# A change to a kernel

A Trainium2 kernel in Tile. Each change is traced through the code before it is run; then its result is given, and at the end why.

## The inputs

From the reference program:

~~~python
D_MODEL = 1024
BATCH = 1
SEQ = 1024
DEPTH = 1
D_MIX = D_MODEL
POOL_WIDTH = D_MIX // 4
POOL_WINDOWS = (2, 4, 8, 16)
N_POOL_GROUPS = len(POOL_WINDOWS)
POOL_GROUP_DIM = POOL_WIDTH // N_POOL_GROUPS
SSD_WIDTH = D_MIX - POOL_WIDTH
SSD_HEAD_DIM = 64
SSD_HEADS = SSD_WIDTH // SSD_HEAD_DIM
SSD_GROUPS = 4
SSD_HEADS_PER_GROUP = SSD_HEADS // SSD_GROUPS
SSD_STATE = 128
SSD_CONV = 4
SSD_CHUNK = 128
SSD_CONV_DIM = SSD_WIDTH + 2 * SSD_GROUPS * SSD_STATE
IN_PROJ_DIM = POOL_WIDTH + SSD_WIDTH + SSD_CONV_DIM + SSD_HEADS
N_EXPERT_GROUPS = 4
EXPERTS_PER_GROUP = 8
N_EXPERTS = N_EXPERT_GROUPS * EXPERTS_PER_GROUP
TOP_K = 2
EXPERT_FF = 512
MOE_BLOCK = 128
NORM_EPS = 1e-6
N_MIXERS = 4
HEAD_DIM = 64
N_Q_HEADS = D_MODEL // HEAD_DIM
N_KV_HEADS = 4
GQA_GROUP = N_Q_HEADS // N_KV_HEADS
ATTN_Q_DIM = N_Q_HEADS * HEAD_DIM
ATTN_KV_DIM = N_KV_HEADS * HEAD_DIM
ATTN_IN_DIM = ATTN_Q_DIM + 2 * ATTN_KV_DIM
SWA_WINDOW = 128
SWA_BLOCK = 128
MOBA_BLOCK = 256
def setup_inputs(seed=0):
    out = dict(first_inputs(seed))
    for name, value in second_inputs(seed + 1).items():
        if name != "x":
            out[name + "_2"] = value
    return out
def setup_inputs(seed=0):
    import zlib
    import numpy as np
    out = dict(_drawn_inputs(seed))
    spreads = {}
    factors = {'b_group': 6.06,
     'b_router': 4.984,
     'norm_mix_2': 5.799,
     'norm_ffn_2': 4.076,
     'swa_sinks_2': 31.464}
    for name, (base, spread) in spreads.items():
        noise = np.random.default_rng([zlib.crc32(name.encode()), seed]).standard_normal(out[name].shape)
        drawn = base * np.exp(spread * noise) if base else spread * noise
        out[name] = __import__('jax').numpy.asarray(drawn.astype(out[name].dtype))
    for name, factor in factors.items():
        out[name] = (out[name] * factor).astype(out[name].dtype)
    return out
~~~

## The kernel

This version passes the check below. Parts that the changes do not touch are left out, as marked.

~~~python
from collections import deque
from contextlib import ExitStack
import numpy as _np
import concourse.bacc as _bacc
import concourse.bass as bass
import concourse.tile as _tile
from concourse import mybir
from concourse.masks import make_identity
F32 = mybir.dt.float32
F32R = mybir.dt.float32r
BF16 = mybir.dt.bfloat16
I32 = mybir.dt.int32
# ... lines 13 to 19 left out
KC = 8
P = 128
# ... lines 22 to 26 left out
        self.k, self.slots, self.tiles = k, slots, {}
# ... lines 28 to 34 left out
class _K:
    def __init__(self, es, nc, tc, I, out, dump=None, stop=99):
        self.nc, self.tc, self.I, self.out = nc, tc, I, out
# ... lines 38 to 41 left out
        self.slab = ent(tc.tile_pool(name="slab", bufs=1))
        self.small = ent(tc.tile_pool(name="small", bufs=2))
        self.psum = ent(tc.tile_pool(name="psum", bufs=1, space=bass.MemoryType.PSUM))
        self.acc_i = 0
    def S(self, i, shape=(P, 1024), dt=F32):
        return self.slab.tile(list(shape), dt, name=f"s{i}")
# ... lines 48 to 53 left out
    def W1(self, name, shape, dt=F32):
        return self.small.tile(list(shape), dt, name=name, bufs=1)
    def bank(self, tag, shape=(P, 512), dt=F32):
        return self.psum.tile(list(shape), dt, name=tag)
    def acc(self, shape=(P, 512)):
        t = self.bank(f"a{self.acc_i % 3}", shape)
        self.acc_i += 1
        return t
    def constants(self):
        nc, I = self.nc, self.I
        cr = self.S(31, [8, P])
        nc.sync.dma_start(cr, I["c"].rearrange("a (b p) -> (a b) p", p=P))
        self.ident = self.C("ident", [P, P])
        make_identity(nc, self.ident)
        pc = self.bank("t0")
        nc.tensor.transpose(pc[:, :8], cr, self.ident[:8, :8])
        self.cs = self.C("cs", [P, 8])
        nc.scalar.activation(self.cs, pc[:, :8], AF.Silu)
        self.ones = self.C("ones", [P, P])
        nc.vector.memset(self.ones, 1.0)
        self.mhalf = self.C("mhalf", [P, 1])
        nc.vector.memset(self.mhalf, -0.5)
        jp = self.S(13, [P, P], I32)
        nc.gpsimd.iota(jp, pattern=[[1, P]], base=0, channel_multiplier=-1)
        self.tri = self.C("tri", [P, P])
        nc.vector.tensor_scalar(self.tri, jp, 0.0, None, op0=ALU.is_ge)
        st = self.S(11, [P, P])
        st2 = self.S(12, [P, P])
        rows = lambda name, n: I[name].flatten_outer_dims().rearrange("a (b p) -> (a b) p", p=P) \
            if len(I[name].shape) > 1 else I[name].rearrange("(b p) -> b p", p=P)
        q = []
        self.vecs = {}
        r = 0
        for name, n in (("b_ada", 48), ("conv_w", 56), ("conv_b", 14)):
            q.append((st[r:r + n], rows(name, n)))
            self.vecs[name] = (0, r)
            r += n
        n1 = r
        r = 0
        for name, n in (("ssd_norm_w", 6), ("pool_scale", 2), ("final_norm_w", 8),
                        ("norm_mix_2", 8), ("norm_ffn_2", 8)):
            q.append((st2[r:r + n], rows(name, n)))
            self.vecs[name] = (1, r)
            r += n
        n2 = r
        self.vec_rows = (st, n1, st2, n2)
        self.dtb = self.C("dtb", [P, 12])
        self.sel = self.C("sel", [P, 12])
        nc.vector.tensor_reduce(self.sel, self.ident.rearrange("p (g c) -> p c g", g=4)[:, 0:12], axis=AX.X, op=ALU.add)
        self.wdt = self.S(22, [P, KC, 32])
        nc.gpsimd.memset(self.wdt, 0.0)
        self.sums, self.rr = self.C("sums", [P, 8, 2]), self.C("rr", [P, 8])
        self.alog = self.C("alog", [P, 12])
        self.dsk = self.C("dsk", [P, 6])
        self.br = self.C("br", [P, 36])
        self.sink = self.C("sink", [P, 16])
        q.append((self.wdt[:, :, 0:12], I["w_in"].rearrange("a (k p) n -> (a p) k n", p=P)[:, :, 2816:2828]))
        q.append((self.dtb, _view(I["dt_bias"], 0, [[0, P], [1, 12]])))
        q.append((self.alog, _view(I["a_log"], 0, [[0, P], [1, 12]])))
        for h in range(2):
            q.append((self.dsk[64 * h:64 * h + 64], _view(I["d_skip"], h, [[0, 64], [2, 6]])))
        q.append((self.br[:, 0:4], _view(I["b_group"], 0, [[0, P], [1, 4]])))
        q.append((self.br[:, 4:36], _view(I["b_router"], 0, [[0, P], [1, 32]])))
        q.append((self.sink, _view(I["swa_sinks_2"], 0, [[0, P], [1, 16]])))
        self.little = q
    def vec_cols(self):
        nc = self.nc
        st, n1, st2, n2 = self.vec_rows
        pv = self.bank("t0")
        nc.tensor.transpose(pv[:, :n1], st[:n1], self.ident[:n1, :n1])
        nc.tensor.transpose(pv[:, 128:128 + n2], st2[:n2], self.ident[:n2, :n2])
        self.vc = self.C("vc", [P, 160])
        nc.vector.tensor_copy(self.vc[:, :n1], pv[:, :n1])
        nc.vector.tensor_copy(self.vc[:, 128:128 + n2], pv[:, 128:128 + n2])
        one = self.vcol("b_ada", 8, 8)
        nc.vector.tensor_scalar(one, one, 1.0, None, op0=ALU.add)
    def vcol(self, name, j, n=1):
        b, r = self.vecs[name]
        o = 128 * b + r + j
        return self.vc[:, o:o + n]
# ... lines 134 to 162 stand in the diff
        pm = self.bank("t1")
        for h in range(n):
            for j in range(8):
                nc.tensor.matmul(pm[:, h * 8 + j:h * 8 + j + 1], acc[h][:, j * P:(j + 1) * P],
                                 self.ones[:, 0:1], start=True, stop=True)
        o = part * 8
        nc.vector.tensor_add(self.modc[:, o:o + 8 * n], pm[:, :8 * n], self.vcol("b_ada", o, 8 * n))
        for h in range(n):
            if part + h in (1, 4):
                s = self.modc[:, o + 8 * h:o + 8 * h + 8]
                nc.vector.tensor_scalar(s, s, 1.0, None, op0=ALU.add)
    def ada_rest(self, part, ks):
        nc = self.nc
        if ks[0] == 0:
            self.ada_acc = self.S(40 + part % 2)
        for k in ks:
            raw = self.S((37, 38, 39, 42, 35, 36)[self.ada_i % 6])
            self.ada_i += 1
            nc.sync.dma_start(raw, self.w_ada[:, k, part * 1024:(part + 1) * 1024])
            if k == 0:
                nc.vector.tensor_scalar(self.ada_acc, raw, self.cs[:, 0:1], None, op0=ALU.mult)
            elif k == ks[0]:
                nc.vector.scalar_tensor_tensor(self.ada_acc, raw, self.cs[:, k:k + 1], self.ada_acc,
                                               op0=ALU.mult, op1=ALU.add)
            else:
                nc.scalar.activation(raw, raw, AF.Copy, scale=self.cs[:, k:k + 1])
                nc.gpsimd.tensor_add(self.ada_acc, self.ada_acc, raw)
        if ks[-1] == KC - 1:
            self.ada_due.append((self.ada_acc, part))
    def rstd(self, ss, out, n):
        self.nc.vector.tensor_scalar(out, ss, 1.0 / n, EPS, op0=ALU.mult, op1=ALU.add)
        self.nc.gpsimd.tensor_tensor(out, out, self.mhalf[:out.shape[0]].to_broadcast(list(out.shape)), op=ALU.pow)
    def h_transposed(self, xn, t0, scale, hi, lo, ks=range(KC)):
        nc = self.nc
        for k in ks:
            pt = self.acc()
            for i in range(4):
                nc.tensor.transpose(pt[:, i * P:(i + 1) * P], xn[i][:, k * P:(k + 1) * P], self.ident)
            a, b = hi(k, t0 // 4), lo(k, t0 // 4)
            nc.scalar.activation(a, pt, AF.Copy, scale=scale[:, k:k + 1])
            nc.vector.scalar_tensor_tensor(b, pt, scale[:, k:k + 1], a, op0=ALU.mult, op1=ALU.subtract)
    def w_load(self, w, col, m, ring):
        i = self.wi
        self.wi += 1
# ... lines 207 to 217 stand in the diff
    def proj_half(self, wt, m, hi, lo, h, evac):
        nc = self.nc
        wh, wl = wt
        ps = self.acc()
        for k in range(KC):
            for n, (a, b) in enumerate(((wh, hi), (wh, lo), (wl, hi))):
                nc.tensor.matmul(ps[:m], a[:, k, :], b(k, h),
                                 start=(k == 0 and n == 0), stop=(k == KC - 1 and n == 2))
        evac(h, ps)
    def proj_T(self, wt, m, hi, lo, evac):
        nc = self.nc
        wh, wl = wt
        ps = [self.acc(), self.acc()]
        for k in range(KC):
            for n, (a, b) in enumerate(((wh, hi), (wh, lo), (wl, hi))):
                for h in range(2):
                    nc.tensor.matmul(ps[h][:m], a[:, k, :], b(k, h),
                                     start=(k == 0 and n == 0), stop=(k == KC - 1 and n == 2))
        for h in range(2):
            evac(h, ps[h])
    def phase1(self):
        nc, I = self.nc, self.I
        self.wi = 0
        ring = ([16, 17], [18, 19], [20, 21])
        self.constants()
        self.modc = self.C("modc", [P, 48])
        self.w_ada = I["w_ada"].rearrange("a (k p) n -> (a p) k n", p=P)
        hi, lo = _Halves(self, (4, 5, 6, 7, 0, 1, 2, 3)), _Halves(self, (8, 9, 10, 11, 12, 13, 14, 15))
        sh1, sc1 = self.modc[:, 0:8], self.modc[:, 8:16]
        w_in = I["w_in"].rearrange("a (k p) n -> (a p) k n", p=P)
        dtb, alog, dsk = self.dtb, self.alog, self.dsk
        order = [(j, 1024 + j * P, P) for j in (0, 1, 2, 6, 7, 10, 11, 3, 4, 5, 8, 9, 12, 13)]
        order += [(f"u{j}", j * P, P) for j in range(2)] + [(f"z{j}", 256 + j * P, P) for j in range(3)]
        ready = {}
        def weights(name):
            while name not in ready or order:
                done = name in ready
                n, col, m = order.pop(0)
                ready[n] = self.w_tile(w_in, col, m, ring)
                if done:
                    break
            return ready.pop(name)
        xt, xT, rs = [], [self.S(23 + k) for k in range(8)], {}
        dtT = self.S(36)
        E = mybir.EngineType
        def load_x(t):
            xt.append(self.S((0, 1, 2, 3, 37, 38, 39, 40)[t]))
            nc.sync.dma_start(xt[t], I["x"][0, t * P:(t + 1) * P, :])
        def load_w():
            n, col, m = order.pop(0)
            return self.w_load(w_in, col, m, ring)
        def square(t):
            rs[t] = self.rr[:, t:t + 1]
            nc.vector.scalar_tensor_tensor(self.S(12 + t % 4), xt[t], 1.0, xt[t], op0=ALU.mult,
                                           op1=ALU.mult, accum_out=rs[t])
            self.rstd(rs[t], rs[t], D)
        def norm(t):
            nc.scalar.activation(xt[t], xt[t], AF.Copy, scale=rs[t])
        def turn(h, k, name):
            banks[h, k] = self.bank(name)
            for i in range(4):
                nc.tensor.transpose(banks[h, k][:, i * P:(i + 1) * P], xt[4 * h + i][:, k * P:(k + 1) * P], self.ident)
        def put(h, k):
# ... lines 281 to 287 stand in the diff
        def part_of(ps, wt, k, h):
            wh, wl = wt
            for n, (a, b) in enumerate(((wh, hi), (wh, lo), (wl, hi))):
# ... lines 291 to 296 stand in the diff
            nc.vector.memset(t_[:, 0:4], 0.0)
        cols = lambda j, h: cin[j][:, 4 + h * 512:4 + (h + 1) * 512]
        for t in range(4):
            load_x(t)
        with self.tc.manual_schedule(engines={E.PE, E.DVE, E.Activation, E.Pool}):
            for t in range(4):
# ... lines 303 to 335 stand in the diff
                turn(1, k, names[k])
            ps[1, 0] = self.bank("r1")
            for k in range(8):
                part_of(ps[1, 0], ready[1], k, 0)
            for k in range(8):
                put(1, k)
                if k < 2:
                    turn(1, 6 + k, names[6 + k])
                if k == 2:
                    nc.scalar.activation(cols(1, 0), ps[1, 0], AF.Copy)
                    ps[0, 1] = self.bank("a0")
                if k > 1:
                    part_of(ps[0, 1], ready[0], k - 2, 1)
            for k in (6, 7):
                part_of(ps[0, 1], ready[0], k, 1)
            evac_dt(1)
            nc.scalar.activation(cols(0, 1), ps[0, 1], AF.Copy)
            ps[1, 1] = self.bank("a1")
            for k in range(8):
                part_of(ps[1, 1], ready[1], k, 1)
            nc.scalar.activation(cols(1, 1), ps[1, 1], AF.Copy)
        pd = self.bank("t0")
        for c in range(8):
            nc.tensor.matmul(pd[:, c * 12:(c + 1) * 12], dtT[:, c * P:(c + 1) * P], self.sel, start=True, stop=True)
        xv = self.S(32, [P, 96])
        nc.vector.tensor_tensor(xv.rearrange("p (c h) -> p c h", h=12), pd[:, :96].rearrange("p (c h) -> p c h", h=12),
                                dtb[:, None, :].to_broadcast([P, 8, 12]), op=ALU.add)
        e = self.S(33, [P, 96])
        u = self.S(34, [P, 96])
        u2 = self.S(35, [P, 96])
        nc.vector.scalar_tensor_tensor(e, xv, -1.0, xv, op0=ALU.mult, op1=ALU.min)
        nc.scalar.activation(e, e, AF.Exp)
        nc.vector.tensor_scalar(u, e, 2.0, None, op0=ALU.add)
        nc.vector.reciprocal(u, u)
        nc.vector.tensor_mul(u, u, e)
        nc.vector.tensor_mul(u2, u, u)
        nc.vector.tensor_scalar(e, u2, 1.0 / 17, 1.0 / 15, op0=ALU.mult, op1=ALU.add)
        for n in (13, 11, 9, 7, 5, 3, 1):
            nc.vector.tensor_mul(e, e, u2)
            nc.vector.tensor_scalar(e, e, 1.0 / n, None, op0=ALU.add)
        nc.vector.tensor_mul(e, e, u)
        nc.vector.tensor_scalar(xv, xv, 0.0, None, op0=ALU.max)
        keep = self.S(22)
        dt = keep[:, 768:864].rearrange("p (c h) -> p c h", h=12)
        dtf = dt.rearrange("p c h -> p (c h)")
        nc.vector.scalar_tensor_tensor(dtf, e, 2.0, xv, op0=ALU.mult, op1=ALU.add)
        nc.scalar.activation(alog, alog, AF.Exp)
        dta = self.S(31, [P, 8, 12])
        nc.vector.scalar_tensor_tensor(dta, dt, -1.0, alog[:, None, :].to_broadcast([P, 8, 12]),
                                       op0=ALU.mult, op1=ALU.mult)
        dtaf = dta.rearrange("p c h -> p (c h)")
        pa = self.bank("t1")
        nc.tensor.matmul(pa[:, 0:96], self.tri, dtaf, start=True, stop=True)
        nc.tensor.matmul(pa[:, 128:224], self.ones, dtaf, start=True, stop=True)
        acs = keep[:, 864:960].rearrange("p (c h) -> p c h", h=12)
        dte = self.C("dte", [P, 8, 12])
        cdec = self.C("cdec", [P, 8, 12])
        nc.vector.tensor_copy(acs.rearrange("p c h -> p (c h)"), pa[:, 0:96])
        nc.vector.tensor_copy(cdec.rearrange("p c h -> p (c h)"), pa[:, 128:224])
        nc.vector.tensor_sub(dte, cdec, acs)
        nc.scalar.activation(dte, dte, AF.Exp)
        nc.scalar.activation(cdec, cdec, AF.Exp)
        xsT = [None] * 6
        BT = [None] * 4
        CT = [None] * 4
        slot_of = {}
        for j in range(6):
            slot_of[j] = 23 + j
        for j in range(4):
            slot_of[6 + j] = 29 + j
            slot_of[10 + j] = 33 + j
        self.ci = 0
        self.ada_due, self.ada_wait, self.ada_i = [], False, 0
        ada_plan = [(part, [0, 1, 2, 3]) if s == 0 else (part, [4, 5, 6, 7])
                    for part in (2, 3, 4, 5) for s in range(2)]
        def xbc(j):
            wt = weights(j) if j > 1 else None
            if len(self.ada_due) > 0 and self.ada_wait:
                a, part = self.ada_due.pop(0)
                self.ada_finish([a], part)
            self.ada_wait = len(self.ada_due) > 0
            if ada_plan:
                with ExitStack() as es:
                    if j == 0:
                        es.enter_context(self.tc.issue_after(self.hold.ins))
# ... lines 421 to 425 left out
            cw = lambda tap: self.vcol("conv_w", tap * 14 + j)
            def evac(h, ps):
                nc.scalar.activation(ci[:, 4 + h * 512:4 + (h + 1) * 512], ps, AF.Copy)
            if j > 1:
                self.proj_T(wt, P, hi, lo, evac)
            nc.vector.tensor_scalar(dst, ci[:, 4:1028], cw(3), self.vcol("conv_b", j),
# ... lines 432 to 438 left out
            elif j < 10:
# ... lines 440 to 444 left out
        def ssd(p, c):
            cs = slice(c * P, (c + 1) * P)
            hs = slice(6 * p, 6 * p + 6)
            pt = self.bank("t0")
# ... lines 449 to 456 left out
            pr = [self.bank("r0"), self.bank("r1")]
# ... lines 458 to 491 left out
            if c < 7:
                xcd = self.W1("xcd", [P, 6, 64])
                nc.gpsimd.tensor_tensor(xcd, xc, dte[:, c, hs, None].to_broadcast([P, 6, 64]), op=ALU.mult)
                pst = self.bank("t0")
# ... lines 496 to 514 left out
        def u_tile(j):
            wt = weights(f"u{j}")
            uT[j] = self.S(29 + j)
            self.proj_T(wt, P, hi, lo,
# ... lines 519 to 543 left out
        def pool_map(j, h):
            ps = self.acc()
            sl = slice(h * 512, h * 512 + 512)
            nc.tensor.matmul(ps, wp[j], uT[j][:, sl], start=True, stop=True)
            sc = self.vcol("pool_scale", j)
            nc.scalar.activation(hi(j, h), ps, AF.Copy, scale=sc)
            nc.vector.scalar_tensor_tensor(lo(j, h), ps, sc, hi(j, h), op0=ALU.mult, op1=ALU.subtract)
# ... lines 551 to 556 left out
        def group_norm(p, h):
# ... lines 558 to 569 left out
            for jj in (0, 2, 1):
                j = 3 * p + jj
                ps = self.acc()
# ... lines 573 to 575 left out
                nc.vector.scalar_tensor_tensor(yT[j][:, sl], yT[j][:, sl], self.vcol("ssd_norm_w", j), ps,
                                               op0=ALU.mult, op1=ALU.mult)
        def split_y(js, h):
            sl = slice(h * 512, h * 512 + 512)
            for j in js:
                nc.scalar.activation(hi(2 + j, h), yT[j][:, sl], AF.Copy)
                nc.vector.tensor_sub(lo(2 + j, h), yT[j][:, sl], hi(2 + j, h))
# ... lines 583 to 608 left out
        for j in range(3):
            self.proj_T(weights(f"z{j}"), P, hi, lo, z_evac(j))
# ... lines 611 to 614 left out
        ring = ([16, 17], [18, 19, 43], [20, 21, 44])
        self.wi = 0
        zw = [self.w_tile(w_in, 256 + j * P, P, ring) for j in (3, 4, 5)]
# ... lines 618 to 623 left out
        def z_half(j, h):
            self.proj_half(zw[j - 3], P, hi, lo, h, z_evac(j))
# ... lines 626 to 650 left out
        self.ychi, self.yclo = hi, lo
# ... lines 652 to 655 left out
    def bcast_into(self, dst, cols):
        nc = self.nc
        for h in range(2):
            ps = self.acc()
# ... lines 660 to 663 left out
    def w_rows(self, src, half, k, raw_slot, hi_slot, lo_slot):
        nc = self.nc
        raw = self.S(raw_slot)
        nc.sync.dma_start(raw, src)
        hi = self.S(hi_slot, dt=F32R)
        lo = self.S(lo_slot, dt=F32R)
        nc.scalar.activation(hi, raw, AF.Copy)
        nc.vector.tensor_sub(lo, raw, hi)
        return hi, lo
# ... lines 673 to 684 left out
    def phase2_weights(self):
        nc = self.nc
        def g1row(half):
            dst = self.W("m", [P, 512])
            ps = self.acc()
            for j in range(4):
                nc.tensor.transpose(ps[:, j * P:(j + 1) * P],
                                    self.modc[:, 16 + 4 * half + j:17 + 4 * half + j].to_broadcast([P, P]), self.ident)
# ... lines 693 to 696 left out
    def phase2(self):
        nc, I = self.nc, self.I
        V = nc.vector
        def tile_half(t, half, W, g):
            sl = slice(half * 512, half * 512 + 512)
            ps = self.acc()
# ... lines 703 to 734 left out
        with self.tc.manual_schedule(engines={E.DVE, E.Activation, E.Pool}):
# ... lines 736 to 748 left out
            mm(6, "t0")
# ... lines 750 to 764 left out
    def router_start(self):
        nc, I, tc = self.nc, self.I, self.tc
# ... lines 767 to 811 left out
        for last, add in self.STEPS:
# ... lines 813 to 824 left out
        self.sc2b = self.bcast_row(self.modc[:, 32:40], 37)
        self.sh2b = self.bcast_row(self.modc[:, 24:32], 38)
        wr = self.S(33, [P, KC, 36])
        nc.gpsimd.dma_start(wr[:, :, 0:4], I["w_group"].rearrange("a (k p) n -> (a p) k n", p=P))
        nc.gpsimd.dma_start(wr[:, :, 4:36], I["w_router"].rearrange("a (k p) n -> (a p) k n", p=P))
        self.lg = A("lg", [P, 8, 36])
        self.wr = A("wr", [P, KC, 36])
        V.tensor_tensor(self.wr, wr, self.modc[:, 32:40, None].to_broadcast([P, KC, 36]), op=ALU.mult)
        pl = self.bank("t0")
        for k in range(KC):
            nc.tensor.matmul(pl[:, 0:36], self.modc[:, 24 + k:25 + k].to_broadcast([P, P]), wr[:, k, :],
# ... lines 836 to 842 left out
    def logit_parts(self):
# ... lines 844 to 861 left out
        def mm(t, bank):
            pl[t] = self.bank(bank)
            for k in range(KC):
                nc.tensor.matmul(pl[t][:, 0:36], hT[t][:, k // 4, (k % 4) * P:(k % 4 + 1) * P], self.wr[:, k, :],
# ... lines 866 to 870 left out
    def logits(self, t):
# ... lines 872 to 877 left out
        mm(t, "t0")
# ... lines 879 to 893 left out
    def route(self, t0, t1):
# ... lines 895 to 899 left out
        n = t1 - t0
        ts_ = slice(t0, t1)
# ... lines 902 to 905 left out
        ix = A(f"ix{t0}", [P, n])
# ... lines 907 to 917 left out
        goh = A(f"goh{t0}", [P, n, 4])
        yield from top1(gl, 4, goh, self.gmx[:, ts_])
        V.tensor_scalar(goh, goh, -1.0, 1e30, op0=ALU.add, op1=ALU.mult)
        em = A(f"em{t0}", [P, n, 32])
# ... lines 922 to 927 left out
        if t0 == 0:
            self.pc, self.pk = self.bank("t1"), self.bank("t2")
            nc.tensor.matmul(self.pk[:, 0:256], onesb, zero, start=True, stop=False)
        for t in range(t0, t1):
            nc.tensor.matmul(self.pc[0:32, 0:32], onesb[:, 0:32], sb[:, t], start=(t == 0), stop=(t == 7))
        for t in range(t0, t1):
# ... lines 934 to 937 left out
    def dispatch(self):
# ... lines 939 to 972 left out
        rows = self.bank("t0")
# ... lines 974 to 986 left out
        at, ov = A("at", [P, 8, 32]), A("ov", [P, 8, 32])
        V.tensor_tensor(ov, rk, caprow, op=ALU.is_ge)
        V.tensor_tensor(at, rk, baserow, op=ALU.add)
        V.tensor_scalar(tl[:, 0:NTAIL], io[0:E_, 0:NTAIL], pi[0:E_, 0:1], None, op0=ALU.is_ge)
        nc.tensor.matmul(pi[0:1, 64:96], ioc[0:E_], poh, start=True, stop=True)
        nc.tensor.matmul(pi[0:1, 96:96 + NTAIL + 1], self.ones[0:E_, 0:1], tl, start=True, stop=True)
# ... lines 993 to 998 left out
        V.tensor_tensor(at, at, ov, op=ALU.add)
# ... lines 1000 to 1032 left out
        self.hold = V.tensor_scalar(self.toki, self.toki, 1, None, op0=ALU.logical_shift_right)
# ... lines 1034 to 1066 left out
    def gates(self):
# ... lines 1068 to 1096 left out
        for i, part in enumerate((gb, gl_)):
            V.tensor_tensor(gv[i], boh, part[:, :, None].to_broadcast([P, 16, NCOL]), op=ALU.mult)
        pg3 = self.bank("a2")
# ... lines 1100 to 1105 left out
        V.tensor_copy(self.gtp, parts_of(self.gt, self.bank("t0"))[:, 0:16])
# ... lines 1107 to 1114 left out
        for last, add in self.STEPS:
# ... lines 1116 to 1120 left out
    def phase4(self):
        nc, I = self.nc, self.I
# ... lines 1123 to 1126 left out
        self.bcast_into(self.g2b, self.modc[:, 40:48])
# ... lines 1128 to 1134 left out
        self.raws = tuple(range(4, 14)) + (30, 26, 38, 34, 18, 19, 0, 1, 2, 3, 20, 21, 43, 44, 17)
        self.yring = (41, 42, 22)
        PAIRS = (("a0", "a1"), ("a2", "t0"), ("t1", "t2"))
# ... lines 1138 to 1145 left out
        def raw_weights(src, i=None):
# ... lines 1147 to 1151 left out
            if self.rawi == self.AHEAD + 1 and self.hold:
                self.tc.add_manual_dep(load.ins, self.hold.ins.name,
# ... lines 1154 to 1156 left out
        def weights(src):
# ... lines 1158 to 1161 left out
            lo = self.S(27 + i, dt=F32R)
            with ExitStack() as es:
                if self.spi <= 3:
                    es.enter_context(self.tc.issue_after(self.hold.ins))
                    es.enter_context(self.tc.issue_after(self.hold_act.ins))
                nc.scalar.activation(hi, raw, AF.Copy)
                V.tensor_sub(lo, raw, hi)
            return hi, lo
# ... lines 1170 to 1294 left out
        for pi, p in enumerate(order):
# ... lines 1296 to 1311 left out
            if p == 0:
                with self.tc.issue_after(self.hold.ins):
# ... lines 1314 to 1324 left out
        self.xring, self.aring, self.raws = ((33,), (35,)), (14, 15), tuple(range(14))
# ... lines 1326 to 1353 left out
    def phase5(self):
        nc, I = self.nc, self.I
# ... lines 1356 to 1358 left out
        ring = ([16, 39], [34, 36, 41], [38, 31, 42])
        fm = self.C("fm", [P, 8])
        G.tensor_mul(fm, self.vcol("norm_mix_2", 0, 8), self.vcol("final_norm_w", 0, 8))
# ... lines 1362 to 1366 left out
        qw = self.qw + [self.w_tile(w, 2 * P, P, ring)]
        hi, lo = _Halves(self, (0, 1, 2, 3, 4, 5, 6, 7)), _Halves(self, (8, 9, 10, 11, 12, 13, 14, 15))
# ... lines 1369 to 1374 left out
        def turn(t, ks, banks):
            for k in ks:
                nc.tensor.transpose(banks[k][:, (t % 4) * P:(t % 4 + 1) * P], x[t][:, k * P:(k + 1) * P], self.ident)
        def split(h, k, banks):
            a, b = hi(k, h), lo(k, h)
            nc.scalar.activation(a, banks[k], AF.Copy, scale=fm[:, k:k + 1])
            V.scalar_tensor_tensor(b, banks[k], fm[:, k:k + 1], a, op0=ALU.mult, op1=ALU.subtract)
        def square(t, src, i):
            junk = self.W("hraw", [P, 1024], BF16)
            nc.scalar.activation(junk, src[t], AF.Square, accum_out=sums[:, t, i:i + 1])
# ... lines 1385 to 1392 left out
        def root_row(h):
            pt = self.bank("t0")
# ... lines 1395 to 1407 left out
        with self.tc.manual_schedule(engines={E.DVE, E.Activation, E.Pool}):
            b0 = [self.acc() for _ in range(3)] + [self.bank(n) for n in ("t0", "t1", "t2", "r0", "r1")]
            for t in range(4):
                turn(t, range(8), b0)
                scaled(t, G if t == 1 else V)
                square(t, x, 0)
                if t != 1:
                    square(t, z, 1)
                if t == 2:
                    square(1, z, 1)
# ... lines 1418 to 1422 left out
            self.proj_half(qw[0], P, hi, lo, 0, q_evac(0))
            b1 = [self.bank(n) for n in ("t1", "t2", "r0", "r1")]
            for t in range(4, 8):
                turn(t, range(4), b1)
                scaled(t, G if t in (4, 6) else V)
                square(t, x, 0)
            self.proj_half(qw[1], P, hi, lo, 0, q_evac(1))
            b1.append(self.bank("t0"))
            for t in range(4, 8):
                turn(t, [4], b1)
            for k in range(5):
                split(1, k, b1)
            self.proj_half(qw[2], P, hi, lo, 0, q_evac(2))
            b1 += [self.bank(n) for n in ("t1", "t2", "r0")]
            for t in range(4, 8):
                turn(t, range(5, 8), b1)
            for k in range(5, 8):
                split(1, k, b1)
            for t in range(4, 8):
                square(t, z, 1)
            root(1)
            root_row(1)
            for j in range(3):
                self.proj_half(qw[j], P, hi, lo, 1, q_evac(j))
            first_block_out(0)
            first_block_out(1)
        for j in range(3, 8):
            if j > 3:
                qT[j] = self.S(19 + j)
            self.proj_T(self.w_tile(w, j * P, P, ring), P, hi, lo, q_evac(j))
        kd = [self.S(i) for i in (27, 28, 29, 30)]
        for j in range(2):
# ... lines 1455 to 1460 left out
            self.proj_T(self.w_tile(w, 1024 + j * P, P, ring), P, hi, lo, evac)
# ... lines 1462 to 1489 left out
        SB = (("a0", "a1"), ("r0", "r1"))
        def v_proj(t):
            if t % 4 == 0:
                vs[t // 4] = self.S((32, 41)[t // 4], [P, 4, 256])
            ps = self.bank("t1" if t in (1, 3) else "a2")
            for k in range(8):
                wh, wl = wv[k // 4]
                for n, (a, b) in enumerate(((hi, wh), (hi, wl), (lo, wh))):
# ... lines 1498 to 1524 left out
        def share(idx):
# ... lines 1526 to 1536 left out
        def turn(idx):
            out = []
            s_ = sc.pop(idx)
            for kt in range(2 if idx >= 4 else 1):
                pt = self.bank(f"t{kt}", [P, 4, P])
                for i in range(4):
                    nc.tensor.transpose(pt[:, (i % 2) * 2 + i // 2, :], s_[:, i, kt * P:(kt + 1) * P], self.ident)
                pT = self.W(("m", "hraw")[kt], [P, 4, P])
                if kt == 0:
                    nc.scalar.activation(pT, pt, AF.Copy)
                else:
                    V.tensor_copy(pT, pt)
                out.append(pT)
            return out
        def values(idx, pTs):
# ... lines 1552 to 1554 left out
            po = self.bank((("a2", "t2") if b else ("t1", "t2"))[idx % 2], [P, 2, P])
# ... lines 1556 to 1564 left out
        with self.tc.manual_schedule(engines={E.PE, E.DVE, E.Activation, E.Pool}):
            low = None
            for it in range(32 + LAG):
                done = it - LAG
                if done >= 0:
                    pT = turn(done)
                if it < 32:
                    scores(it)
                if 0 < it < 33:
                    share(it - 1)
# ... lines 1575 to 1598 left out
    def phase6(self):
        nc, I = self.nc, self.I
# ... lines 1601 to 1607 left out
        nf = self.vcol("norm_ffn_2", 0, 8)
# ... lines 1609 to 1611 left out
        bfree = deque(("a0", "a1", "a2", "t0", "t1", "t2", "r0", "r1"))
        held = {}
# ... lines 1614 to 1619 left out
        def bank():
            tag = bfree.popleft()
            return tag, self.bank(tag)
# ... lines 1623 to 1763 left out
        def fetch():
# ... lines 1765 to 1767 left out
            hi, lo = get((n, "h", j), dt=F32R), get((n, "l", j), dt=F32R)
            A.activation(hi, raw, AF.Copy)
            V.tensor_sub(lo, raw, hi)
            put("raw")
            ad[n, j] = hi, lo
# ... lines 1773 to 1887 left out
def _build(nc, tc, I, out, dump=None, stop=99):
# ... lines 1889 to 1905 left out
    I = {n: nc.dram_tensor(n, a.shape, mybir.dt.from_np(a.dtype), kind="ExternalInput").ap() for n, a in arrays.items()}
# ... lines 1907 to 1913 left out
_NAMES = ("x", "c", "w_ada", "b_ada", "w_in", "w_pool", "pool_scale", "conv_w", "conv_b", "dt_bias", "a_log",
# ... lines 1915 to 1917 left out
~~~

## The check

Each version is built for the chip and then run in the instruction-level simulator with its race detector on. The run must end, and the outputs must be finite and agree with the reference within bounds. A version can fail by a data race, a semaphore race, a deadlock, NaN or inf, wrong values, a read of memory that it has not written, or a refusal by the build. The simulator fills memory that was never written with NaN and refuses most reads of bytes that still belong to an earlier tile. Tile gives a tile its slot at its first write; tiles of one tag take their slots in the order in which the code first writes them, while other ready work may be reordered; a deadlock over slots is found when the kernel is built.

## Change 1, to the kernel above

~~~diff
--- before.py
+++ after.py
@@ -134,29 +134,28 @@
     def ada_first(self):
         nc, I = self.nc, self.I
         acc = [self.S(42), self.S(41)]
-        ring = (31, 32, 33, 34, 35, 36, 37, 38, 39, 40)
-        def columns(part):
-            o = 8 * part
+        ring = tuple(range(31, 37)) + tuple(range(23, 31)) + (20, 21)
+        pm = self.bank("a2", [P, 4, 8])
+        def columns(i, m, c):
             for j in range(8):
-                nc.tensor.matmul(pm[:, o + j:o + j + 1], acc[part][:, j * P:(j + 1) * P], self.ones[:, 0:1],
-                                 start=True, stop=True)
-            nc.vector.tensor_add(self.modc[:, o:o + 8], pm[:, o:o + 8], self.vcol("b_ada", o, 8))
+                nc.tensor.matmul(pm[:, i, j:j + 1], m[:, j * P:(j + 1) * P], c, start=True, stop=True)
         for part in range(2):
             for k in range(8):
-                raw = self.S(ring[(8 * part + k) % 10])
+                raw = self.S(ring[8 * part + k])
                 nc.sync.dma_start(raw, self.w_ada[:, k, part * 1024:(part + 1) * 1024])
                 if self.little and (part, k) != (1, 7):
                     nc.sync.dma_start(*self.little.pop(0))
                 c = self.cs[:, k:k + 1]
                 if k == 0:
                     nc.vector.tensor_scalar(acc[part], raw, c, None, op0=ALU.mult)
+                elif k < 7:
+                    nc.vector.scalar_tensor_tensor(acc[part], raw, c, acc[part], op0=ALU.mult, op1=ALU.add)
                 else:
-                    nc.vector.scalar_tensor_tensor(acc[part], raw, c, acc[part], op0=ALU.mult, op1=ALU.add)
+                    columns(2 * part, acc[part], self.ones[:, 0:1])
+                    columns(2 * part + 1, raw, c)
                 if (part, k) == (1, 4):
                     self.vec_cols()
-                    pm = self.bank("t0")
-                    columns(0)
-        columns(1)
+        return pm
     def ada_finish(self, acc, part):
         nc = self.nc
         n = len(acc)
@@ -207,11 +206,15 @@
         raw = self.S(ring[0][i % len(ring[0])], [P, KC, m])
         self.nc.sync.dma_start(raw, w[:, :, col:col + m])
         return raw, m, ring[1][i % len(ring[1])], ring[2][i % len(ring[2])]
-    def w_split(self, loaded):
+    def w_split(self, loaded, share=False):
         raw, m, h, l = loaded
         hi, lo = self.S(h, [P, KC, m], F32R), self.S(l, [P, KC, m], F32R)
         self.nc.scalar.activation(hi, raw, AF.Copy)
-        self.nc.vector.tensor_sub(lo, raw, hi)
+        if share:
+            self.nc.vector.tensor_sub(lo[:, 0:4], raw[:, 0:4], hi[:, 0:4])
+            self.nc.gpsimd.tensor_sub(lo[:, 4:], raw[:, 4:], hi[:, 4:])
+        else:
+            self.nc.vector.tensor_sub(lo, raw, hi)
         return hi, lo
     def w_tile(self, w, col, m, ring):
         return self.w_split(self.w_load(w, col, m, ring))
@@ -281,7 +284,7 @@
             raw, g = xT[k][:, h * 512:h * 512 + 512], 32 * (k % 4)
             nc.scalar.activation(raw, banks[h, k], AF.Identity, scale=sc1[:, k:k + 1], bias=sh1[:, k:k + 1])
             nc.vector.tensor_copy(hi(k, h), raw)
-            self.hold = (nc.gpsimd if k in (1, 4) else nc.vector).tensor_sub(lo(k, h), raw, hi(k, h))
+            self.hold = (nc.gpsimd if k in LOWS else nc.vector).tensor_sub(lo(k, h), raw, hi(k, h))
             if k == 0:
                 banks[h] = self.bank("t0")
             nc.tensor.matmul(banks[h][g:g + 32], self.wdt[:, k], raw, start=(k < 4), stop=(k >= 4))
@@ -291,6 +294,7 @@
                 nc.tensor.matmul(ps, a[:, k, :], b(k, h), start=(k == 0 and n == 0), stop=(k == KC - 1 and n == 2))
         def evac_dt(h):
             self.hold_act = nc.scalar.activation(dtT[:, h * 512:h * 512 + 512], banks[h], AF.Copy)
+        LOWS = (2, 5)
         banks = {}
         cin = [self.S(43 + i, [P, 1028]) for i in range(2)]
         for t_ in cin:
@@ -303,33 +307,41 @@
                 square(t)
                 norm(t)
             names = ("r0", "r1", "t2", "t1", "a0", "a1", "a2", "r0")
-            for k in range(7):
+            for k in range(6):
                 turn(0, k, names[k])
-            self.ada_first()
+            pm = self.ada_first()
             wr = [load_w()]
             for t in range(4, 8):
                 load_x(t)
             wr.append(load_w())
             while self.little:
                 nc.sync.dma_start(*self.little.pop(0))
+            mod = [self.modc[:, 8 * part:8 * part + 8] for part in range(2)]
+            for part in range(2):
+                nc.vector.tensor_add(mod[part], pm[:, 2 * part], self.vcol("b_ada", 8 * part, 8))
+            square(4)
+            for part in range(2):
+                nc.vector.tensor_add(mod[part], mod[part], pm[:, 2 * part + 1])
+            square(5)
             put(0, 0)
-            ready[0] = self.w_split(wr[0])
+            ready[0] = self.w_split(wr[0], True)
+            turn(0, 6, "a2")
+            turn(0, 7, "r0")
             ps = {}
             for k in range(8):
                 if k:
                     put(0, k)
-                if k == 0:
-                    turn(0, 7, "r0")
                 if k == 1:
                     ps[0, 0] = self.bank("r1")
                 if k:
                     part_of(ps[0, 0], ready[0], k - 1, 0)
-                if k in (1, 3, 5, 7):
-                    square(4 + k // 2)
+                if k in (1, 3):
+                    square(6 + k // 2)
+                if k in (1, 2, 4, 6):
                     norm(4 + k // 2)
             part_of(ps[0, 0], ready[0], 7, 0)
             evac_dt(0)
-            ready[1] = self.w_split(wr[1])
+            ready[1] = self.w_split(wr[1], True)
             nc.scalar.activation(cols(0, 0), ps[0, 0], AF.Copy)
             names = ("t2", "t1", "a0", "a1", "a2", "r0", "t2", "t1")
             for k in range(6):
~~~

### Trace

1. The hunks, in order.
- `ada_first`: the raw ring becomes 16 slab tags, 31..36, 23..30, 20, 21. `pm` becomes a [P,4,8] tile on bank a2. Row k = 7 goes to PE (`columns`) instead of DVE. The final adds leave the function and `pm` is returned.
- `w_split`: `share` splits the `lo` subtraction between DVE (chunks 0..3) and Pool (chunks 4..7).
- `put`: Pool takes k in `LOWS`, now (2, 5) in place of (1, 4).
- `phase1`: six turns precede `ada_first`. Four adds on `modc` and `square(4)`, `square(5)` precede `put(0, 0)`. Turns 6 and 7 follow the first split. The k tests for squares and norms change.

2. Does the ring stay in range and map one load to each tag? `ring[8 * part + k]`: (0,0) is 31, (0,5) is 36, (0,6) is 23, (0,7) is 24, (1,0) is 25, (1,5) is 30, (1,6) is 20, (1,7) is 21. The largest index is 15 and 6 + 8 + 2 = 16 entries. No raw waits for another raw's slot.

3. Tags 23..30 are also `xT = [self.S(23 + k) for k in range(8)]`, called before `ada_first`. Would the raws collide with them? A slot is given at first write. `xT[0]` is first written by the Identity activation in `put(0, 0)`, after every raw in code order. The last readers of raws 23 and 25..30 are DVE multiply-adds (25 is a k = 0 `tensor_scalar`). Raw 24 is (0,7), read by PE in `columns(1, raw, c)`. All of these precede the first put, so each slot wait points backward.

4. The same question for 36, 20, 21 and 31. `dtT = self.S(36)` is first written in `evac_dt(0)`, long after raw (0,5). Tag 31 held `cr`, whose only reader is the transpose in `constants`. Tags 20 and 21 are the `lo` weights of the ring `([16, 17], [18, 19], [20, 21])`, first written in `w_split(wr[0], True)` and `w_split(wr[1], True)`, after `ada_first`. Tags 37..40, which x tiles 4..7 use, now hold no raws at all, so `square(4)` waits only for its own load.

5. Pool now writes half of a `lo` tile whose slot DVE takes first. Could Pool overwrite a raw still being read? Slot 20's last reader is DVE at (1,6); slot 21's is PE at (1,7). On Pool the subtraction stands behind the `pow` of `square(4)` and `square(5)` under the manual schedule. `square(5)` follows the add of `pm[:, 2 * part + 1]` for both parts, and that add needs the PE result from raw 21. Pool's own data dependencies therefore already sit behind both reads. The Trainium skill's GPSIMD page warns that consecutive Pool instructions are no barrier between Q7 cores for partitions a different core wrote. Here each core reads only its own partitions, and `raw` and `hi` come from DMA and Act, so that warning does not bite. The two halves `lo[:, 0:4]` and `lo[:, 4:]` are disjoint and cover all KC = 8. All operands are in SBUF, so Pool may take them.

6. Arithmetic of the modulation. For part 0: k = 0 initialises `acc[0]`, k = 1..6 enter the `elif k < 7`, and k = 7 enters the `else`. `columns(0, acc[0], ones)` gives the column sums of seven terms in `pm[:, 0]`. `columns(1, raw, c)` gives the sum over partitions of raw times `cs[:, 7]` in `pm[:, 1]`. Part 1 fills `pm[:, 2]` and `pm[:, 3]`. The shapes are stationary [P,P], moving [P,1], output [P,1], all fp32. The adds form `pm[:, 2*part]` + b_ada + `pm[:, 2*part+1]`: all eight terms and the bias. The one in scale columns 8..15 is added by `vec_cols` at (1,4), before the adds. Row DMAs for `st` and `st2` are the first eight `little` entries, issued in part 0.

7. Does `start=True` on 32 columns of one bank destroy anything? The PSUM page states that the flag clears the written bits over the bank and not the data. No later matmul adds to these columns, so each value stays. Each add has one PSUM input and one SBUF input, within that page's limit for VectorE.

8. Banks by hand. Turns 0..5 take r0, r1, t2, t1, a0, a1; `pm` takes a2; `pv` takes t0. Does PE meet a bank still needed later? `turn(0, 6, "a2")` follows the four adds, the last readers of `pm`. `turn(0, 7, "r0")` follows `put(0, 0)`, which reads r0. `banks[0]` on t0 follows the `vec_cols` copies. `ps[0, 0]` on r1 at k = 1 follows `put(0, 1)`. In the second half a2 and r0 are retaken for turns 4 and 5 after `put(0, 6)` and `put(0, 7)`. Every reuse points backward, so no PE cycle forms.

9. Squares and norms. Squares 4 and 5 come early; k = 1 gives 6 and k = 3 gives 6 + 1 = 7. Norms: k = 1, 2, 4, 6 give 4, 5, 6, 7. Each norm follows its square: norm 6 at k = 4 after square 6 at k = 1, norm 7 at k = 6 after square 7 at k = 3. All precede `turn(1, 0)`.

10. The squares' scratch is `self.S(12 + t % 4)`, tags 12..15. `st2` also lies on 12, and its last reader is `vec_cols` inside `ada_first`, before `square(4)`. Tags 12..15 are also in the `lo` list of `_Halves`, whose mapping is left out. If entry k served chunk k, `lo(4, 0)` would land on 12 at k = 4, and the last new square, on tag 15, comes at k = 3. If the first four entries serve half 0, tags 12..15 wait for `put(1, k)`. Either way the squares come first.

11. `LOWS` is assigned after `def put` but before its first call, and both are in `phase1`, so the name resolves. `self.hold` ends as the DVE subtraction of `put(1, 7)`, since 7 is not in (2, 5). The Pool subtraction at k = 2 stands between the `pow` of squares 6 and 7, with inputs from earlier Act and DVE work. The consumer `part_of(..., k - 1, 0)` comes one trip later.

12. No fault was found. The riskiest new access is Pool's write to `lo[:, 4:]` over raws 20 and 21; `square(5)` behind the last `pm` add closes it. Next is the a2 reuse, closed by the adds standing before `turn(0, 6, "a2")`. What remains is unseen code and the builder's handling of a slot first written by two engines. The forecast is a pass.

Verdict before the run: it passes the check (chance of passing: 87 in 100).

### Result

The version passed the check.

## Why change 1 passed

A near version deadlocked:

~~~text
DeadlockException: Deadlock detected!
Tile s16_665 (needed by I-666, InstDMACopy from kernel.py::208) is waiting for a slot of tag 's16' (without tag= or offset=, a tile's tag is its name) of pool 'slab' (bufs=1); all of that tag's slots are held by s16_277.
Tile s17_671 (needed by I-672, InstDMACopy from kernel.py::208) is waiting for a slot of tag 's17' (without tag= or offset=, a tile's tag is its name) of pool 'slab' (bufs=1); all of that tag's slots are held by s17_287.
[cut]
~~~

From that version to this one (the hunks that bear on the fault; 3 others are left out):

~~~diff
--- before.py
+++ after.py
@@ -135,13 +135,12 @@
         nc, I = self.nc, self.I
         acc = [self.S(42), self.S(41)]
-        ring = (31, 32, 33, 34, 35, 36, 37, 38, 39, 40)
-        def columns(part, m, c, start):
-            o = 8 * part
+        ring = tuple(range(31, 37)) + tuple(range(23, 31)) + (20, 21)
+        pm = self.bank("a2", [P, 4, 8])
+        def columns(i, m, c):
             for j in range(8):
-                nc.tensor.matmul(pm[part][:, j:j + 1], m[:, j * P:(j + 1) * P], c, start=start, stop=not start)
-        pm = [self.bank(n) for n in ("t0", "a2")]
+                nc.tensor.matmul(pm[:, i, j:j + 1], m[:, j * P:(j + 1) * P], c, start=True, stop=True)
         for part in range(2):
             for k in range(8):
-                raw = self.S(ring[(8 * part + k) % 10])
+                raw = self.S(ring[8 * part + k])
                 nc.sync.dma_start(raw, self.w_ada[:, k, part * 1024:(part + 1) * 1024])
                 if self.little and (part, k) != (1, 7):
@@ -153,6 +152,6 @@
                     nc.vector.scalar_tensor_tensor(acc[part], raw, c, acc[part], op0=ALU.mult, op1=ALU.add)
                 else:
-                    columns(part, acc[part], self.ones[:, 0:1], True)
-                    columns(part, raw, c, False)
+                    columns(2 * part, acc[part], self.ones[:, 0:1])
+                    columns(2 * part + 1, raw, c)
                 if (part, k) == (1, 4):
                     self.vec_cols()
@@ -314,11 +317,13 @@
             while self.little:
                 nc.sync.dma_start(*self.little.pop(0))
+            mod = [self.modc[:, 8 * part:8 * part + 8] for part in range(2)]
+            for part in range(2):
+                nc.vector.tensor_add(mod[part], pm[:, 2 * part], self.vcol("b_ada", 8 * part, 8))
             square(4)
+            for part in range(2):
+                nc.vector.tensor_add(mod[part], mod[part], pm[:, 2 * part + 1])
             square(5)
-            for part in range(2):
-                nc.vector.tensor_add(self.modc[:, 8 * part:8 * part + 8], pm[part][:, 0:8],
-                                     self.vcol("b_ada", 8 * part, 8))
             put(0, 0)
-            ready[0] = self.w_split(wr[0])
+            ready[0] = self.w_split(wr[0], True)
             turn(0, 6, "a2")
             turn(0, 7, "r0")
~~~

The place most easily broken is PSUM tag t0, which `vec_cols` takes for `pv` at `if (part, k) == (1, 4):`. The line that keeps it free is `pm = self.bank("a2", [P, 4, 8])`.

In the near version `pm = [self.bank(n) for n in ("t0", "a2")]` put part 0 on t0, first written at (0, 7). Its reader, the add into `modc`, stood after `square(5)`. The transpose into `pv` needs t0 released by that add, while the add reads `vcol("b_ada", ...)`, written by the copies out of `pv`. That is a cycle.

The printed message names only s16_665 and s17_671, held by s16_277 and s17_287. These are likely the weight loads, whose splits stand behind the stuck adds. The t0 pair is not printed. The rule is the message's: with `bufs=1` a new tile waits until the holder is released.

The earlier kernel also used t0, but its `pm = self.bank("t0")` came after `self.vec_cols()`.

A second fault in the near version was not run. Eight `start=True` columns share a bank, and per the PSUM page each clears the bank's written bits. The following matmuls without the flag would overwrite columns 0 to 6. This version gives each sum its own column and adds on DVE.

On a chip. No chip run of this version is shown, and a pass in the simulator leaves that open.

The trace in hindsight. Step 8 decided it: `pm` takes a2, `pv` takes t0, and a2 is retaken only after the four adds. Step 7 closed the flag risk soundly.

Step 4 is false in "so `square(4)` waits only for its own load". Its scratch is `self.S(12)`, which must wait for `st2` to be released after `vec_cols`, as step 10 says. It also stands behind the first two `modc` adds on DVE.

Step 10 rests on the left-out mapping of `_Halves`, treated by two guessed cases. The result settles that this mapping and the slots first written by two engines cause no build cycle.

To carry over. When a PSUM tile is made earlier or kept longer, look for any helper called between its first write and its last read that takes the same tag, above all one whose output that last reader needs.
